# A change to a kernel

A Trainium2 kernel in raw Bass. Each change is traced through the code before it is run; then its result is given, and at the end why.

## The inputs

From the reference program:

~~~python
D_MODEL = 2048
BATCH = 1
SEQ = 256
DEPTH = 1
HEAD_DIM = 128
N_ATTN_HEADS = 8
ATTN_WIDTH = N_ATTN_HEADS * HEAD_DIM
N_CONV_GROUPS = 8
CONV_CH = N_CONV_GROUPS * HEAD_DIM
MIX_WIDTH = ATTN_WIDTH + CONV_CH
IN_COLS = 3 * ATTN_WIDTH + 2 * CONV_CH
CONV_K = 31
MOBA_BLOCK = 256
MOBA_TOPK = 3
Q_CHUNK = 128
D_FF = -(-8 * D_MODEL // (3 * 256)) * 256
N_MOD = 6
RMS_EPS = 1e-6
LN_EPS = 1e-5
NEG_INF = -1e30
CHUNK = 64
N_META = 16
D_ATTN = D_MODEL // 2
ATTN_HEADS = D_ATTN // HEAD_DIM
POOL_WINDOWS = (2, 4, 8, 16)
N_POOL_GROUPS = len(POOL_WINDOWS)
D_POOL = D_MODEL // 2
POOL_GROUP_DIM = D_POOL // N_POOL_GROUPS
D_FF_2 = 11 * D_MODEL // 4
CONV_WIDTH = 3
Q_BLOCK = 128
EPS = 1e-6
SPLIT_SIZES = (D_ATTN, D_ATTN, D_ATTN, ATTN_HEADS, D_POOL, D_MODEL, D_MODEL)
SPLIT_IDX = tuple(int(i) for i in np.cumsum(SPLIT_SIZES)[:-1])
D_IN = sum(SPLIT_SIZES)
F_OFF = 3 * D_ATTN
_drawn_inputs = setup_inputs
def setup_inputs(seed=0):
    out = dict(first_inputs(seed))
    for name, value in second_inputs(seed + 1).items():
        if name != "x":
            out[name + "_2"] = value
    return out
def setup_inputs(seed=0):
    import zlib
    import numpy as np
    out = dict(_drawn_inputs(seed))
    spreads = {}
    factors = {'mix_pre_g': 7.378,
     'mix_post_g': 7.185,
     'conv_b': 4.908,
     'conv_ln_g': 7.377,
     'conv_ln_b': 8.0,
     'ffn_pre_g': 5.957,
     'ffn_post_g': 7.903,
     'mix_pre_g_2': 3.217,
     'mix_post_g_2': 11.642,
     'ffn_pre_g_2': 9.057,
     'ffn_conv_b_2': 21.383,
     'ffn_post_g_2': 65.15}
    for name, (base, spread) in spreads.items():
        noise = np.random.default_rng([zlib.crc32(name.encode()), seed]).standard_normal(out[name].shape)
        drawn = base * np.exp(spread * noise) if base else spread * noise
        out[name] = __import__('jax').numpy.asarray(drawn.astype(out[name].dtype))
    for name, factor in factors.items():
        out[name] = (out[name] * factor).astype(out[name].dtype)
    return out
~~~

## The kernel

This version passes the check below. Parts that the changes do not touch are left out, as marked.

~~~python
import numpy as np
import concourse.bass as bass
from concourse import mybir
from contextlib import ExitStack, contextmanager
D = 2048
KT = D // 128
SEQ, META = 256, 16
ALL = SEQ + META
LIVE0 = META - 2
LIVE = ALL - LIVE0
HD, HEADS = 128, 8
DA = HD * HEADS
AT = DA // 128
# ... lines 14 to 19 left out
SCALE = HD ** -0.5
NEG = -1e30
RING = 4
LEAD = 3
QT = LIVE // 3
QW = (128, 256, 272)
QO = (0, 128, 384)
QSUM = sum(QW)
# ... lines 28 to 38 left out
ADA_RING = 3
# ... lines 40 to 45 left out
ADA_ADDED = range(9, 22, 2)
# ... lines 47 to 49 left out
SB, ST = slice(META, ALL), slice(LIVE0, ALL)
SF = slice(META, ALL + 2)
ROW = 320
class Count:
    def __init__(self, start=0):
        self.c, self.i, self.per, self.c0 = start, None, 0, 0
    def enter(self, i, per):
        self.i, self.per, self.c0 = i, per, self.c
    def leave(self, trips):
        assert self.c - self.c0 == self.per, (self.c - self.c0, self.per)
        self.c, self.i = self.c0 + self.per * trips, None
    def at(self, mult=1, add=0):
        base = self.c * mult + add
        return base if self.i is None or not self.per else self.i * (self.per * mult) + base
    def div(self, d, mult, add):
        base = (self.c // d) * mult + add
        if self.i is None or not self.per:
            return base
        assert self.per % d == 0
        return self.i * (self.per // d * mult) + base
    def mod(self, d):
        assert self.i is None or self.per % d == 0
        return self.c % d
    def next(self, n=1, mult=1, add=0):
        self.c += n
        return self.at(mult, add)
# ... lines 76 to 88 left out
def loop(eng, trips, *counts):
    flat = []
    for c, per in counts:
        if isinstance(c, Banks):
            flat += [(c.had[0], (per + 1) // 2), (c.had[1], per // 2)]
        else:
            flat.append((c, per))
    counts = flat
    with eng.Fori(0, trips) as i:
        for c, per in counts:
            c.enter(i, per)
        yield i
    for c, _ in counts:
        c.leave(trips)
def ds(start, size=1):
    return bass.ds(start, size)
def build(nc, tokens, params, conv_taps, f_bias, ada_first, ada_w, w_in, w_out, w_gate, w_up, w_down, w_in_2, w_f_2,
# ... lines 106 to 109 left out
    with ctx:
        base = (nc.sbuf_base + 31) // 32 * 32
        sizes = dict(raw=RING * 4096, hi=RING * 4096, lo=RING * 4096, xt=KT * ALL * 4,
                     hhi=20480, hlo=20736, r1=20480, r2=37888, r3=32768)
# ... lines 114 to 118 left out
        def place(name, reg, off, shape, dt=f32):
            n = 4
            for s in shape[1:]:
                n *= s
            spans = {"hhi": ("hhi", "hlo")}.get(reg, (reg,))
            assert off + n <= sum(sizes[r] for r in spans), name
            return nc.alloc_sbuf_tensor_at(name, shape, dt, offset=base + region[reg] + off, align_bytes=4)
        def rows(name, reg, off, n, dt=f32r):
            assert off + 4 * (ROW * (n - 1) + ALL + 2) <= sizes[reg] + 256, name
            return nc.alloc_sbuf_tensor_at(name, [128, n, ROW], dt, offset=base + region[reg] + off, align_bytes=4)
        def sb(name, shape, dt=f32):
            return ctx.enter_context(nc.sbuf_tensor(name, shape, dt))
        def sem(name):
            return ctx.enter_context(nc.semaphore(name))
# ... lines 133 to 138 left out
        h_hi = [rows(f"h_hi{n}", "hhi", off, KT) for n, off in enumerate((184, 192, 192))]
        h_lo = [rows(f"h_lo{n}", "hlo", off, KT) for n, off in enumerate((184, 192, 192))]
        h_whole_hi, h_whole_lo = rows("h_whole_hi", "hhi", 128, KT), rows("h_whole_lo", "hlo", 128, KT)
        ada_pre = place("ada_pre", "r3", 0, [128, 4, D])
        rows_pre = place("rows_pre", "r2", 0, [128, 2, 512])
# ... lines 144 to 146 left out
        y1 = rows("y1", "hhi", 128, KT, f32)
        c_hi = rows("c_hi", "hlo", 128, AT)
        c_lo = rows("c_lo", "hlo", 128 + AT * ROW * 4, AT)
        m_hi = rows("m_hi", "r1", 248, KT)[:, :, 0:LIVE]
        u2 = place("u2", "r1", 0, [128, AT, META + ALL])
        a1_hi = place("a1_hi", "r2", 192, [128, AT, SEQ], f32r)
        a1_lo = place("a1_lo", "r2", 8384, [128, AT, SEQ], f32r)
        qkv1 = place("qkv1", "r2", 16640, [128, 3, 2, SEQ])
        sm1 = place("sm1", "r2", 22784, [128, 2 * SEQ])
        v_t1 = place("v_t1", "r2", 24832, [128, 2, 128])
        p_t1 = place("p_t1", "r2", 25856, [128, 384])
        sq_pair = [place(f"sq_pair{n}", reg, off, [128, 2, 2, SUM_W[n]])
                   for n, (reg, off) in enumerate((("r1", 0), ("r2", 27200), ("r3", 4352), ("r2", 29248)))]
        sq_sum = [place(f"sq_sum{n}", reg, off, [128, 2, SUM_W[n]])
                  for n, (reg, off) in enumerate((("r1", 4096), ("r2", 31296), ("r3", 0), ("r2", 33344)))]
        sq = place("sq", "r2", 28672, [128, 2, SEQ])
        sq_four = place("sq_four", "r2", 4096, [128, 4, 4, SEQ])
        sq_all = place("sq_all", "r2", 20480, [128, 4, SEQ])
        sq2 = place("sq2", "r3", 29856, [128, 2, LIVE])
        x_t = place("x_t", "r3", 8448, [128, 2, D])
        hid_hi_b = place("hid_hi_b", "r3", 192, [128, 4, SEQ], f32r)
        hid_lo_b = place("hid_lo_b", "r3", 4288, [128, 4, SEQ], f32r)
        tg = place("tg", "r2", 20992, [128, 4, LIVE])
        tu = place("tu", "r2", 25120, [128, 4, LIVE])
        us = place("us", "r2", 20992, [128, 8, LIVE])
        sigg = place("sigg", "r2", 30720, [128, 2, SEQ])
        cvb = place("cvb", "r2", 32768, [128, SEQ])
        a_hi = place("a_hi", "r2", 0, [128, AT, ALL], f32r)
        a_lo = place("a_lo", "r2", AT * ALL * 4, [128, AT, ALL], f32r)
        y2 = place("y2", "r2", 0, [128, KT, ALL])
        m_lo = rows("m_lo", "r2", 2 * AT * ALL * 4 + 248, KT)[:, :, 0:LIVE]
        hid = place("hid", "r2", 0, [128, 4, SEQ])
        sg = place("sg", "r2", 4096, [128, 4, SEQ])
        va = place("va", "r2", 8192, [128, 4, SEQ])
        hid_hi = place("hid_hi", "r2", 12480, [128, 4, SEQ], f32r)
        hid_lo = place("hid_lo", "r2", 16576, [128, 4, SEQ], f32r)
        qkv = place("qkv", "r2", 17408, [128, 3, 2, ALL])
        sm = place("sm", "r2", 23936, [128, QSUM])
        v_t = place("v_t", "r2", 26560, [128, 3, 128])
        p_t = place("p_t", "r2", 28096, [128, 6 * QT])
        win = place("win", "r2", 34048, [128, 2, META + ALL])
        ada_raw = place("ada_raw", "r3", 0, [128, ADA_RING, D])
        acc = place("acc", "r3", ADA_RING * 8192, [128, D])
        rows_sb = place("rows_sb", "r3", ADA_RING * 8192, [128, 2, 512])
        pl_hi = rows("pl_hi", "r3", 248, AT)[:, :, 0:LIVE]
        pl_lo = rows("pl_lo", "r3", AT * ROW * 4 + 248, AT)[:, :, 0:LIVE]
# ... lines 193 to 201 stand in the diff
        cwt = sb("cwt", [128, AT, CONV_K])
        ident = sb("ident", [128, 128])
# ... lines 204 to 209 stand in the diff
        spread = sb("spread", [128, 128])
        stat = sb("stat", [128, ALL])
# ... lines 212 to 218 stand in the diff
        col = sb("col", [128, 2, 3])
        bank = ctx.enter_context(nc.psum_tensor("bank", [128, 8, 512], f32))
        B_S, B_N, B_P, B_V = 4, 5, 6, 7
        adab, ccol, pscale = pcol[:, 0, 0:96], pcol[:, 0, 96:112], pcol[:, 0, 112:120]
        g_mix1, g_mixp1, g_ffn1, g_ffnp1 = (pcol[:, 1, 16 * n:16 * n + 16] for n in range(4))
# ... lines 224 to 227 left out
        N_U, N_GA, N_GP = 12, 16, 24
# ... lines 229 to 235 left out
        consts = sem("consts")
# ... lines 237 to 266 left out
        shift_hi = sem("shift_hi")
        gate_ready, gate_sig = sem("gate_ready"), sem("gate_sig")
        qkv_ready, u_ready, f_scaled = sem("qkv_ready"), sem("u_ready"), sem("f_scaled")
        tapped = sem("tapped")
        y_zero, acc_zero = sem("y_zero"), sem("acc_zero")
        conv_step = sem("conv_step")
        mu_sum, cen_ready = sem("mu_sum"), sem("cen_ready")
        ln_term, ln_silu = sem("ln_term"), sem("ln_silu")
        mix_hi, mix_ready = sem("mix_hi"), sem("mix_ready")
        sel_ready = sem("sel_ready")
        s_done = sem("s_done")
        v_done = sem("v_done")
        soft = sem("soft")
        p_masked = sem("p_masked")
        v_copied, p_exp = sem("v_copied"), sem("p_exp")
        p_ready = sem("p_ready")
        pt_done, pt_copied = sem("pt_done"), sem("pt_copied")
        o_done = sem("o_done")
        o_hi, o_lo = sem("o_hi"), sem("o_lo")
        hid_ready = sem("hid_ready")
        hid_hi_ready, hid_lo_ready = sem("hid_hi_ready"), sem("hid_lo_ready")
        tap_ready = sem("tap_ready")
        tap_next = sem("tap_next")
        gelu_ready = sem("gelu_ready")
# ... lines 291 to 297 stand in the diff
        m_ready, m_hi_ready, m_lo_ready = sem("m_ready"), sem("m_hi_ready"), sem("m_lo_ready")
        x_turned, x_copied, y_turned = sem("x_turned"), sem("x_copied"), sem("y_turned")
        out_ready = sem("out_ready")
        stored = sem("stored")
        block = ctx.enter_context(nc.Block())
        def fp(ap):
            return ap.bitcast(f32)
        def both(b):
            return bank[:, b, :].rearrange("p (o n) -> p o n", o=2)
        def two(row, width):
            return row[:, 0:width].rearrange("p (a n) -> p a n", a=1).to_broadcast([128, 2, width])
        @block.sync
        def _(sp):
            halves = Count()
            def half(src):
                slot = halves.mod(RING)
                sp.wait_ge(lo_ready, halves.at(1, 1))
                sp.dma_start(raw[:, slot].rearrange("p t n -> p (t n)"), src).then_inc(raw_loaded[slot], 16)
                halves.next()
            def block(w, q, n):
                return w[ds(q, 1), ds(n, 1)].rearrange("a b p m -> p (a b m)")
# ... lines 319 to 348 left out
            with loop(sp, 4, (halves, 12)) as i:
# ... lines 350 to 354 left out
            def ffn(gate, up, up0, down, ups_at_once):
# ... lines 356 to 361 left out
                with loop(sp, NCHUNK - 2, (halves, 24)) as i:
# ... lines 363 to 382 left out
            with loop(sp, 3, (halves, 16)) as i:
# ... lines 384 to 390 left out
            with loop(sp, 7, (halves, 12)) as i:
                this = sp.snap(i)
                ga = sp.snap(i + 1 + N_GA)
                gp = sp.snap(i + 1 + N_GP)
# ... lines 395 to 397 left out
                k_tiles(w_in_2, gp)
                k_tiles(w_attn_o_2, nxt, 2)
            k_tiles(w_pool_o_2, 7, 2)
            with loop(sp, 4, (halves, 8)) as i:
# ... lines 402 to 405 left out
            for m, (c, t) in enumerate(TURNS):
# ... lines 407 to 411 left out
        def _(gp):
            gp.memset(ident[:, :], 0.0).then_inc(consts, 1)
            gp.memset(ones[:, :], 1.0).then_inc(consts, 1)
            gp.memset(eps[:, 0:1], 1e-6).then_inc(consts, 1)
            gp.memset(eps[:, 1:2], 1e-5).then_inc(consts, 1)
            gp.wait_ge(consts, 4)
            gp.affine_select(out=ident[:, :], in_=ident[:, :], compare_op=ALU.not_equal, fill=1.0,
                             base=0, pattern=[[-1, 128]], channel_multiplier=1).then_inc(consts, 1)
            gp.memset(mask[:, :], 0.0).then_inc(consts, 1)
            gp.wait_ge(consts, 6)
            m = mask[:, 0:512].rearrange("p (j k) -> p j k", j=2)
            gp.affine_select(out=m, in_=m, compare_op=ALU.is_ge, fill=NEG, base=0,
                             pattern=[[128, 2], [-1, SEQ]], channel_multiplier=1).then_inc(consts, 1)
            def ada_load(a):
                slot, (part, kt) = ADA_SLOT[a], ADA_ROW[a]
                before = [b for b in range(a) if ADA_SLOT[b] == slot]
                if before:
                    gp.wait_ge(ada_used, before[-1] + 1)
                gp.dma_start(ada_raw[:, slot], ada_w[128 * kt:128 * kt + 128, (part - 2) * D:(part - 1) * D])\
                  .then_inc(ada_loaded[slot], 16)
            gp.memset(spread[:, :], 0.0).then_inc(spread_ready, 1)
            gp.wait_ge(spread_ready, 1)
            for g in range(4):
                gp.memset(spread[32 * g:32 * g + 1, :], 1.0).then_inc(spread_ready, 1)
            gp.wait_ge(ada_sum, 8)
# ... lines 437 to 440 left out
            gp.wait_ge(spread_ready, 5)
            gp.wait_ge(mod_ready, 3)
            gp.memset(acc[:, :], 0.0).then_inc(acc_zero, 1)
            gp.wait_ge(acc_zero, 1)
            gp.wait_ge(h_ready, 3 * KT)
            gp.memset(y[:, :, SB], 0.0).then_inc(y_zero, 1)
# ... lines 447 to 467 stand in the diff
        def _(act):
            halves, done, banks = Count(), Count(RING), Banks()
            def convert():
                if halves.i is None and halves.c >= HALVES:
                    return
                slot = halves.mod(RING)
                act.wait_ge(raw_loaded[slot], halves.div(RING, 16, 16))
                act.wait_ge(half_used, halves.at(1, 1))
                act.activation(w_hi[:, slot], raw[:, slot], ACT.Copy).then_inc(hi_ready, 1)
# ... lines 477 to 497 left out
            sqs, terms = Count(), Count()
            def square(src, cols, kt):
                if sqs.c >= 2:
                    act.wait_ge(sq_used, sqs.at(1, -1))
                act.activation(sq[:, kt % 2, 0:cols.stop - cols.start], src[:, kt, cols], ACT.Square)\
                   .then_inc(sq_ready, 1)
                sqs.next()
            def squares(src, cols, n=KT, ready=None):
                for kt in range(n):
                    if ready is not None:
                        act.wait_ge(ready[0], ready[1].next())
                    square(src, cols, kt)
            def root(width, n=D, ready=None):
# ... lines 511 to 514 left out
                act.activation(stat[:, 0:width], bank[:, B_N, 0:width], ACT.Sqrt, scale=1.0 / n,
                               bias=eps[:, 0:1] if n == D else eps[:, 1:2]).then_inc(root_ready, 1)
            def col_sqrt(step):
                n, w = SUM_COLS[step]
                act.wait_ge(sum_ready, step + 1)
                act.activation(col[0:w, 0, 0:n], bank[0:w, B_N, 0:n], ACT.Sqrt, scale=1.0 / D, bias=eps[0:w, 0:1])\
                   .then_inc(col_root, 1)
            def pair_square(step, j, src, added=None):
# ... lines 523 to 526 left out
                act.activation(sq_pair[step][:, j % 2], src, ACT.Square).then_inc(pair_squared, 1)
            def scale_y(dst, src, kt, gain):
                return act.activation(dst, src, ACT.Copy, scale=gain[:, kt:kt + 1])
            def warm_root():
                act.activation(warm[:, :], eps[:, 0:1], ACT.Sqrt)
            def next_h(step, squared, cols, gain):
                width = cols.stop - cols.start
                for q in range(4):
                    for p in (2 * q, 2 * q + 1):
                        act.wait_ge(x_ready, 8 * step + p + 1)
                        for kt in (2 * p, 2 * p + 1):
                            act.activation(h_hi[step][:, kt, cols], xt[:, kt, cols], ACT.Copy, scale=gain[:, kt:kt + 1])\
# ... lines 539 to 545 left out
                act.activation(stat[:, 0:width], bank[:, B_N, 0:width], ACT.Copy).then_inc(quads_copied, 1)
                root(width, ready=(quads_total, step + 1))
            def h_tile(kt, cols, shift=None):
                act.wait_ge(term_ready, terms.next())
                if shift is None:
                    act.activation(h1_hi[:, kt, :], y[:, kt, cols], ACT.Copy).then_inc(h_hi_ready, 1)
                else:
                    act.activation(h1_hi[:, kt, :], y[:, kt, cols], ACT.Identity,
                                   bias=shift[:, kt:kt + 1]).then_inc(h_hi_ready, 1)
            cens = Count()
            def copy_rows(n, b):
                act.activation(rows_sb[:, n % 2], bank[:, b, :], ACT.Copy).then_inc(row_copied, 1)
            def copy_first(q, second):
                act.wait_ge(pre_used, 4 + 8 * q + 4 + 4 * second)
                act.activation(rows_pre[:, second], bank[:, B_V if second else B_P, :], ACT.Copy).then_inc(row_copied, 1)
# ... lines 561 to 567 left out
            act.wait_ge(consts, 5)
# ... lines 569 to 600 left out
            def exps(sm, tiles, v_parts):
                act.wait_ge(v_done, vs.next())
                for dst, src in v_parts:
                    act.activation(dst, src, ACT.Copy).then_inc(v_copied, 1)
                act.wait_ge(p_masked, masked.next())
                for rows, o, w, j in tiles:
                    act.activation(sm[0:rows, o:o + w], sm[0:rows, o:o + w], ACT.Exp, bias=mx[0:rows, j:j + 1],
                                   accum_out=rs[0:rows, j:j + 1]).then_inc(p_exp, 1)
            def copy_pt(parts):
                act.wait_ge(pt_done, pts.next())
                for dst, src in parts:
                    act.activation(dst, src, ACT.Copy).then_inc(pt_copied, 1)
            def round_out(a_hi, head, width):
                act.wait_ge(o_done, outs.next())
                act.activation(a_hi[:, ds(head), 0:width], bank[:, B_P:B_P + 1, 0:width], ACT.Copy).then_inc(o_hi, 1)
# ... lines 616 to 630 left out
            def heads1(pair, last=False):
                for n in range(12):
# ... lines 633 to 643 left out
                    if n in (5, 8, 11):
                        g = n // 4 - 1 + n // 11
                        act.wait_ge(half_used, done.next(4))
                        act.activation(qkv1[:, g], both(g), ACT.Copy).then_inc(bank_free[g], 1)
# ... lines 648 to 656 left out
            for n in range(32):
# ... lines 658 to 662 left out
                if n < 2:
                    for t in range(4 * n, 4 * n + 4):
                        act.wait_ge(ln_term, t + 1)
                        act.activation(cv[:, t, :], cv[:, t, :], ACT.Silu, bias=lnb[:, t:t + 1]).then_inc(ln_silu, 1)
                        act.wait_ge(ln_silu, t + 1)
                        act.activation(c_hi[:, t, SB], cv[:, t, :], ACT.Copy).then_inc(mix_hi, 1)
# ... lines 669 to 697 left out
            def late_gate(b, t):
                for o in range(2):
                    act.wait_ge(bank_free[b + o], banks.read)
                    act.activation(sg[:, t + o], tg[:, t + o, 0:SEQ], ACT.Silu, bias=tg[:, t + o, SEQ:SEQ + 1]).then_inc(gate_ready, 1)
            def hid_round(t, hi=hid_hi):
                for o in range(2):
                    act.wait_ge(hid_ready, hids.next())
                    act.activation(hi[:, t + o], hid[:, t + o], ACT.Copy).then_inc(hid_hi_ready, 1)
# ... lines 706 to 730 left out
            def up1(i, b, t, hi=hid_hi):
                for o in range(2):
                    act.wait_ge(bank_free[b + o], banks.read)
                    act.activation(hi[:, t + o], hid[:, t + o], ACT.Copy).then_inc(hid_hi_ready, 1)
            def tap(dst, slot, i, b, t, first):
                for o in range(2):
                    ch = i * 4 + (t + o + first)
                    act.wait_ge(bank_free[b + o], banks.read)
                    act.activation(dst[:, t + o:t + o + 1, :], us[:, slot + o:slot + o + 1, 0:SEQ], ACT.Identity,
                                   scale=pcol[:, 4, ds(ch)], bias=pcol[:, 3, ds(ch)]).then_inc(tap_ready, 1)
# ... lines 741 to 751 left out
            def ffn(first, gate, up, step, n_taps, gain, with_ada):
# ... lines 753 to 760 left out
                with loop(act, 8, (halves, 24), (done, 24), (banks, 8), (hids, n_taps // 2), (taps, n_taps)) as i:
# ... lines 762 to 772 left out
                def copy_x(m):
                    c, t = TURNS[m]
                    act.wait_ge(x_turned, m + 1)
                    act.activation(x_t[:, t, 512 * c:512 * c + 512], bank[:, X_BANKS[m % 3], :], ACT.Copy)\
# ... lines 777 to 812 left out
            def forget_gates(step):
                if step == 0:
                    act.wait_ge(f_scaled, 1)
                    act.activation(lf[1][:, 256:], lf[1][:, 256:], ACT.Identity, bias=bf[:, :]).then_inc(f_step, 1)
                else:
                    act.wait_ge(f_step, step)
                if step == 1:
                    act.activation(sc_in[:, :], lf[1][:, 256:], ACT.Abs).then_inc(f_step, 1)
                if step == 2:
                    act.activation(sc_in[:, :], sc_in[:, :], ACT.Exp, scale=-1.0).then_inc(f_step, 1)
                if step == 3:
                    act.activation(sc_in[:, :], sc_in[:, :], ACT.Ln, bias=1.0).then_inc(f_step, 1)
            every = slice(0, ALL)
            attend2 = lambda n, pair: attend(
                n, pair, sm, [(QT, QO[j], QW[j], j) for j in range(3)],
                [(v_t[:, 0:2, :], quarters(B_V, 2)), (v_t[0:META, 2, :], bank[0:META, B_V, 256:384])],
                [(p_t[:, 0:5 * QT], bank[:, B_P, 0:5 * QT]),
                 (p_t[0:META, 5 * QT:6 * QT], bank[0:META, B_V, 384:384 + QT])], a_hi, LIVE)
            def biased(n, body):
                b = banks.close()
                for o in range(2):
                    act.wait_ge(bank_free[b + o], banks.read)
                    if n < 3:
                        dst, bias = qkv[:, n, o:o + 1, every if n else ST], b_qkv[:, ds(body * 2 + (AT * n + o))]
                        act.activation(dst, dst, ACT.Identity, bias=bias).then_inc(qkv_ready, 1)
                    else:
                        dst, bias = u2[:, ds(body * 2 + o), META:], b_u[:, ds(body * 2 + o)]
                        act.activation(dst, dst, ACT.Identity, bias=bias).then_inc(u_ready, 1)
# ... lines 841 to 845 left out
            convert()
            done.next(2)
            for step in range(4):
                forget_gates(step)
            for n in (2, 3):
                for _ in range(4):
# ... lines 852 to 861 stand in the diff
                    attend2(n, pair)
                    if n in (11, 14):
                        d_round(pair * 2 + n // 14, n // 14)
                    if n in (5, 8, 12, 15):
                        done.next(4)
                        biased((5, 8, 12, 15).index(n), body)
            ds_made = Count()
            def d_round(t, slot):
                act.wait_ge(d_ready, ds_made.next())
                act.activation(d_hi[:, ds(t)], sq2[:, slot:slot + 1, 0:LIVE], ACT.Copy).then_inc(d_hi_ready, 1)
            with loop(act, 3, (halves, 16), (done, 16), (banks, 4), (vs, 2), (masked, 2), (pts, 2), (outs, 2), (ds_made, 2)) as i:
                heads2(i + 1, i)
            ms = Count()
            def gate(dst, bias, tile):
                b = banks.close()
                for o in range(2):
                    act.wait_ge(bank_free[b + o], banks.read)
                    act.activation(dst[:, o:o + 1], dst[:, o:o + 1], ACT.Sigmoid,
                                   bias=bias[:, ds(tile + o)]).then_inc(gate_sig, 1)
# ... lines 881 to 889 left out
            for g in range(4):
# ... lines 891 to 895 left out
                for o in range(2):
                    t = 2 * g + o
                    act.activation(pl_hi[:, t], bank[:, b + o, 0:LIVE], ACT.Copy, scale=pscale[:, t:t + 1])\
# ... lines 899 to 903 left out
            for (b, read), dst, bias in zip(gates, (ga_s, gp_s), (b_ga, b_gp)):
                for o in range(2):
                    act.wait_ge(bank_free[b + o], read)
                    act.activation(dst[:, o:o + 1], dst[:, o:o + 1], ACT.Sigmoid, bias=bias[:, o:o + 1])\
# ... lines 908 to 911 left out
            def mix(body):
                skip(2, 1)
                for o in range(2):
                    act.wait_ge(m_ready, ms.next())
                    act.activation(m_hi[:, ds(body * 2 + o)], gp_s[:, o:o + 1], ACT.Copy).then_inc(m_hi_ready, 1)
            with loop(act, 7, (halves, 12), (done, 12), (banks, 4), (ms, 2)) as i:
# ... lines 918 to 925 left out
            added = Count(2 * 8)
# ... lines 927 to 934 left out
            def out_scaled(b, tile):
                for o in range(2):
                    act.activation(y2[:, ds(tile + o), ST], bank[:, b + o:b + o + 1, 0:LIVE], ACT.Copy,
                                   scale=g_mixp2[:, ds(tile + o)]).then_inc(bank_free[b + o], 1)
            warm_root()
            with loop(act, 3, (halves, 8), (done, 8), (banks, 2), (added, 2)) as i:
# ... lines 941 to 949 left out
        def _(dve):
            halves, done, banks = Count(), Count(RING), Banks()
            def convert():
# ... lines 953 to 956 left out
                dve.tensor_tensor(w_lo[:, slot], raw[:, slot], fp(w_hi[:, slot]), ALU.subtract).then_inc(lo_ready, 1)
# ... lines 958 to 1011 left out
            def next_x(step, src, cols, h_cols=None, gain=None, late=()):
# ... lines 1013 to 1024 left out
                for q in range(4):
# ... lines 1026 to 1030 left out
                    for p in pairs:
                        dve.wait_ge(y_normed, 8 * step + p + 1)
                        dve.tensor_tensor(xt[:, 2 * p:2 * p + 2, cols], xt[:, 2 * p:2 * p + 2, cols],
                                          src[:, 2 * p:2 * p + 2, cols], ALU.add).then_inc(x_ready, 1)
# ... lines 1035 to 1086 left out
            steps = Count(1)
            def conv(t, first, last):
                def u(j):
                    return upad[:, ds(t), j:j + SEQ]
                w = lambda j: cwt[:, ds(t), j]
                dst = (cv[:, ds(t), :], cvb[:, :].rearrange("p (a n) -> p a n", a=1))
                for j in range(first, last):
# ... lines 1094 to 1097 left out
                    if j == 0:
                        op = dve.tensor_scalar(dst[0], u(0), w(0), cb[:, ds(t)], ALU.mult, ALU.add)
# ... lines 1100 to 1108 left out
            rows, slot_loads = Count(3 * KT - len(ADA_ADDED)), [Count() for _ in range(ADA_RING)]
            for a in range(3 * KT - len(ADA_ADDED)):
                slot_loads[ADA_SLOT[a]].next()
            def ada_row(dst, slot, kt, first=False):
                dve.wait_ge(ada_loaded[slot], slot_loads[slot].next(1, 16))
                dve.wait_ge(ada_used, rows.at())
                if first:
                    op = dve.tensor_scalar(dst[:, :], ada_raw[:, slot], cact[:, kt:kt + 1], None, ALU.mult)
                else:
                    op = dve.scalar_tensor_tensor(out=dst[:, :], in0=ada_raw[:, slot], scalar=cact[:, ds(kt)],
                                                  in1=dst[:, :], op0=ALU.mult, op1=ALU.add)
                op.then_inc(ada_used, 1)
                rows.next()
# ... lines 1122 to 1140 left out
                    conv_ops(4)
            for n in range(8):
                convert()
                conv_ops(5)
            dve.wait_ge(half_used, done.next(8))
            gated(1, 3)
# ... lines 1147 to 1152 stand in the diff
                dve.wait_ge(soft, soft_n.next(len(parts)))
                for o, w, j in tiles:
                    dve.reduce_max(mx[0:rows, j:j + 1], sm[0:rows, o:o + w], AX.X).then_inc(soft, 1)
                dve.wait_ge(soft, soft_n.next(len(tiles)))
                n = len(tiles)
                dve.tensor_scalar(mx[0:rows, 0:n], mx[0:rows, 0:n], -1.0, None, ALU.mult).then_inc(p_masked, 1)
            def softmax_norm(sm, tiles, rows):
                n = len(tiles)
                dve.wait_ge(p_exp, exped.next(n))
                dve.reciprocal(rs[0:rows, 0:n], rs[0:rows, 0:n]).then_inc(soft, 1)
                dve.wait_ge(soft, soft_n.next())
                for o, w, j in tiles:
                    dve.tensor_scalar(sm[0:rows, o:o + w], sm[0:rows, o:o + w], rs[0:rows, j:j + 1], None, ALU.mult)\
                       .then_inc(p_ready, 1)
            def out_rest(a_hi, a_lo, head, width):
                dve.wait_ge(o_hi, outs.next())
                dve.tensor_tensor(a_lo[:, ds(head), 0:width], bank[:, B_P:B_P + 1, 0:width],
                                  fp(a_hi[:, ds(head), 0:width]), ALU.subtract).then_inc(o_lo, 1)
            def attend(n, pair, sm, parts, tiles, rows, a_hi, a_lo, width):
                if n in (5, 9):
                    out_rest(a_hi, a_lo, pair * 2 + n // 9, width)
                if n in (1, 5):
                    softmax_max(sm, parts, tiles, rows)
                if n in (3, 7):
                    softmax_norm(sm, tiles, rows)
            attend1 = lambda n, pair: attend(n, pair, sm1, [(0, 512, bank[:, B_S, :])], [(0, SEQ, 0), (SEQ, SEQ, 1)],
                                             128, a1_hi, a1_lo, SEQ)
            for body in range(4):
                for n in range(12):
# ... lines 1182 to 1184 left out
                    if body == 0 and n == 11:
# ... lines 1186 to 1188 left out
                        dve.wait_ge(consts, 7)
# ... lines 1190 to 1192 left out
                    if body == 3 and n == 7:
# ... lines 1194 to 1196 left out
                        for t in range(AT):
                            dve.tensor_tensor(cv[:, t, :], cv[:, t, :], stat[:, 0:SEQ], ALU.subtract).then_inc(cen_ready, 1)
# ... lines 1199 to 1205 left out
            for n in range(32):
# ... lines 1207 to 1213 left out
                if n in (1, 2):
                    for t in range(4 * n - 4, 4 * n):
                        dve.wait_ge(mix_hi, t + 1)
                        dve.tensor_tensor(c_lo[:, t, SB], cv[:, t, :], fp(c_hi[:, t, SB]), ALU.subtract)\
# ... lines 1218 to 1223 left out
                if n == 13:
                    dve.memset(rstd2[:, SEQ:SEQ + 2], 1.0).then_inc(shift_hi, 1)
                    dve.memset(fp(h_hi[0][:, :, ALL + 1:ALL + 2]), 0.0).then_inc(shift_hi, 1)
                    dve.memset(fp(h_lo[0][:, :, ALL + 1:ALL + 2]), 0.0).then_inc(shift_hi, 1)
                    dve.wait_ge(shift_hi, 4)
                    dve.tensor_tensor(h_lo[0][:, :, ALL:ALL + 1], mod[:, 3].rearrange("p (t a) -> p t a", a=1),
                                      fp(h_hi[0][:, :, ALL:ALL + 1]), ALU.subtract).then_inc(shift_hi, 1)
# ... lines 1231 to 1247 left out
            hids, taps, nexts, gelus, gates, made = (Count() for _ in range(6))
            def scaled(dst, src, width, first=0, rows=128):
                return dve.tensor_tensor(dst, src, rstd2[0:rows, first:first + width].rearrange("p (a n) -> p a n", a=1),
# ... lines 1251 to 1336 left out
            def more_taps(dst, slot, i, b, t, first, meanwhile=None):
# ... lines 1338 to 1342 left out
                for k in (1, 2):
                    for o in range(2):
# ... lines 1345 to 1349 left out
                        dve.scalar_tensor_tensor(out=dst[:, t + o:t + o + 1, :], in0=us[:, slot + o:slot + o + 1, k:k + SEQ],
                                                 scalar=pcol[:, 4 + k, ds(ch)], in1=dst[:, t + o:t + o + 1, :],
# ... lines 1352 to 1364 left out
            def ffn(first, gate, up, n_taps, with_ada, step):
# ... lines 1366 to 1370 left out
                with loop(dve, 8, (halves, 24), (done, 24), (banks, 8), (hids, 4), (taps, 2 * n_taps),
                          (nexts, 2 * n_taps), (gelus, n_taps), (made, 2 * n_taps), (rows, 2 * with_ada),
# ... lines 1373 to 1396 left out
            def projected(n, body):
                b = banks.close()
                first = 0 if n else LIVE0
                for o in range(2):
                    dst = qkv[:, n, o:o + 1, first:] if n < 3 else u2[:, ds(body * 2 + o), META:]
# ... lines 1402 to 1411 left out
            dve.tensor_tensor(lf[1][:, 256:], bank[0:HEADS, B_N, 0:ALL], rstd2[0:HEADS, :], ALU.mult).then_inc(f_scaled, 1)
# ... lines 1413 to 1417 left out
            dve.scalar_tensor_tensor(out=lf[0][:, 256:], in0=lf[1][:, 256:], scalar=0.0, in1=sc_in[:, :],
                                     op0=ALU.min, op1=ALU.subtract).then_inc(scan, 1)
            for n in range(9):
                dve.wait_ge(scan, n + 1)
                a, b, s = lf[n % 2], lf[(n + 1) % 2], 1 << n
                dve.tensor_tensor(b[:, 256:], a[:, 256:], a[:, 256 - s:256 + ALL - s], ALU.add).then_inc(scan, 1)
# ... lines 1424 to 1437 stand in the diff
            for _ in range(2):
# ... lines 1439 to 1445 stand in the diff
                w = WINDOWS[t // 2]
                last, s = u2[:, t, :], 1
                dve.wait_ge(u_ready, t // 2 * 2 + 2)
                k = 0
                while s < w:
# ... lines 1451 to 1461 left out
                full = slice(META + LIVE0, META + ALL)
                args = dict(op0=ALU.mult, op1=ALU.subtract)
                if LIVE0 + 1 < w:
                    dve.scalar_tensor_tensor(out=sq2[:, t % 2, 0:1], in0=last[:, full.start:full.start + 1],
                                             scalar=1.0 / (LIVE0 + 1), in1=u2[:, t, full.start:full.start + 1], **args)\
# ... lines 1467 to 1474 left out
            def d_rest(t):
                dve.wait_ge(d_hi_ready, t + 1)
                dve.tensor_tensor(d_lo[:, t], sq2[:, t % 2, 0:LIVE], fp(d_hi[:, t]), ALU.subtract).then_inc(d_lo_ready, 1)
# ... lines 1478 to 1488 left out
            sigs = Count()
            def gated_by(dst):
                dve.wait_ge(half_used, done.next(4))
                b = banks.close()
                for o in range(2):
                    scaled(dst[:, o:o + 1], bank[:, b + o:b + o + 1, 0:LIVE], LIVE, LIVE0).then_inc(bank_free[b + o], 1)
# ... lines 1495 to 1512 left out
            for g in range(4):
                b = banks.close()
                for o in range(2):
                    t = 2 * g + o
                    dve.wait_ge(pl_hi_ready, t + 1)
                    dve.scalar_tensor_tensor(out=pl_lo[:, t], in0=bank[:, b + o, 0:LIVE], scalar=pscale[:, t:t + 1],
                                             in1=fp(pl_hi[:, t]), op0=ALU.mult, op1=ALU.subtract)\
# ... lines 1520 to 1529 left out
            ms = Count()
            def mix(body):
# ... lines 1532 to 1539 left out
                for o in range(2):
                    dve.wait_ge(m_hi_ready, ms.next())
                    t = ds(body * 2 + o)
                    dve.tensor_tensor(m_lo[:, t], gp_s[:, o:o + 1], fp(m_hi[:, t]), ALU.subtract).then_inc(m_lo_ready, 1)
# ... lines 1544 to 1586 left out
        def _(pe):
# ... lines 1588 to 1617 left out
            sqs = Count()
# ... lines 1619 to 1625 left out
            def ada_products(rows, slot, kt, b):
                for g in range(4):
                    mm = pe.matmul(bank[32 * g:32 * g + 32, b, :], cact[:, kt:kt + 1].to_broadcast([128, 32]),
                                   rows[:, slot, 512 * g:512 * g + 512], start=kt == 0, stop=kt == KT - 1)
# ... lines 1630 to 1634 left out
            def turn_rows(n, b):
                pe.wait_ge(row_copied, n + 7)
                for j in range(4):
                    mm = pe.matmul(bank[:, b, 496 + j:512:4], rows_sb[:, n % 2, 128 * j:128 * j + 128], ident[:, 0:128:32],
                                   start=True, stop=True)
                mm.then_inc(ada_sum, 1)
            def keep_busy(n):
                for _ in range(n):
                    pe.matmul(bank[:, B_V, :], ident[:, :], pcol[:, 3:7, :].rearrange("p a n -> p (a n)"),
                              start=True, stop=True)
            pe.wait_ge(consts, 5)
            pe.wait_ge(cact_ready, 1)
            def piece(i):
# ... lines 1648 to 1651 left out
                for r in range(4):
                    kt = 4 * pc + r
                    mm = pe.matmul(bank[32 * r:32 * r + 32, B_V if second else B_P, :],
                                   cact[:, kt:kt + 1].to_broadcast([128, 32]), ada_pre[:, i % 4, 512 * r:512 * r + 512],
# ... lines 1656 to 1703 left out
            for n in range(8):
                if n == 1:
                    pe.wait_ge(ag_up, 3)
                if n:
                    ada_row(ada, B_N)
                    ada += 1
                if n == 0:
                    pe.wait_ge(ag_sig, 1)
# ... lines 1712 to 1718 stand in the diff
                        mm = pe.matmul(dst, lhs, rhs, start=m == 0, stop=m == len(mats) - 1)
                mm.then_inc(s_done, 1)
                for dst, src in v_parts:
                    mm = pe.transpose(dst, src, ident[:, :])
                mm.then_inc(v_done, 1)
            def turn_p(n_tiles, parts):
                pe.wait_ge(p_ready, probs_n.next(n_tiles))
                for dst, src in parts:
                    rows = src.shape[0]
                    mm = pe.transpose(dst, src, ident[0:rows, 0:rows])
                mm.then_inc(pt_done, 1)
            def weigh(n_pt, n_v, parts):
                pe.wait_ge(pt_copied, ptc.next(n_pt))
                pe.wait_ge(v_copied, vtc.next(n_v))
                for m, (dst, v, p) in enumerate(parts):
                    mm = pe.matmul(dst, v, p, start=m == 0, stop=m == len(parts) - 1)
                mm.then_inc(o_done, 1)
            B = lambda b, lo, hi, rows=128: bank[0:rows, b, lo:hi]
            def attend1(n, v_ready):
                q, k, v = (lambda o, j=j: qkv1[:, j, o, :] for j in range(3))
                def head(o):
                    scores([[(B(B_S, 256 * j, 256 * j + 256), q(o)[:, 128 * j:128 * j + 128], k(o))] for j in range(2)],
                           [(B(B_V, 128 * t, 128 * t + 128), v(o)[:, 128 * t:128 * t + 128]) for t in range(2)])
                if n == 1:
                    pe.wait_ge(bank_free[2], v_ready)
                    head(0)
# ... lines 1745 to 1750 left out
                if n == 5:
                    head(1)
            used = [banks.had[b // 2].at(1, 1) for b in range(4)]
            def half_one(b, x_hi, x_lo, kts, first, last, free=None):
# ... lines 1755 to 1761 left out
                for k, kt in enumerate(kts):
# ... lines 1763 to 1800 left out
            for n, (j, q) in enumerate(W_OUT_ORDER):
# ... lines 1802 to 1852 left out
            def turn(b, src, c, t):
                for k in range(4):
                    mm = pe.transpose(bank[:, b, 128 * k:128 * k + 128],
                                      src[:, 4 * c + k, META + 128 * t:META + 128 * t + 128], ident[:, :])
# ... lines 1857 to 1894 left out
            downs = Count()
            def ffn(step, squared, sq_cols, with_ada):
# ... lines 1897 to 1918 left out
                with loop(pe, 8, (halves, 24), (banks, 8), (downs, 4)):
# ... lines 1920 to 1941 left out
                    for m in range(3):
                        turn_x(m)
                pair_sums(step + 1, (pair_squared, 8 * step + 16))
            ffn(0, y, SB, True)
            every, narrow = slice(0, ALL), slice(0, LIVE)
# ... lines 1947 to 1958 stand in the diff
                    pe.wait_ge(qkv_ready, biases.next(6))
                    head(0)
                if n in (4, 8):
                    P = lambda j, k, w=128: sm[0:QT, QO[j] + 128 * k:QO[j] + 128 * k + w]
                    turn_p(3, [(B(B_P, 0, QT), P(0, 0)), (B(B_P, QT, 2 * QT), P(1, 0)),
                               (B(B_P, 2 * QT, 3 * QT), P(2, 0)), (B(B_P, 3 * QT, 4 * QT), P(1, 1)),
                               (B(B_P, 4 * QT, 5 * QT), P(2, 1)), (B(B_V, 384, 384 + QT, META), P(2, 2, META))])
                if n in (5, 9):
                    weigh(2, 2, [(B(B_P, 0, LIVE), v_t[:, 0, :], p_t[:, 0:3 * QT]),
                                 (B(B_P, QT, LIVE), v_t[:, 1, :], p_t[:, 3 * QT:5 * QT]),
                                 (B(B_P, 2 * QT, LIVE), v_t[0:META, 2, :], p_t[0:META, 5 * QT:6 * QT])])
                if n == 5:
                    head(1)
            two_groups(1, ST, y, every, every)
            pe.wait_ge(root_ready, 4)
            for q in range(2):
                half(lambda kt: h_hi[1][:, kt, every], lambda kt: h_lo[1][:, kt, every], range(8 * q, 8 * q + 8), ALL,
# ... lines 1976 to 1983 stand in the diff
            def pool_part(h, g):
                slot = halves.mod(RING)
                if g == 0:
                    pe.wait_ge(lo_ready, halves.at(1, RING + 1))
                    pe.wait_ge(d_lo_ready, 4 * h + 4)
# ... lines 1989 to 2014 left out
            pe.wait_ge(o_lo, 2 * HEADS)
            product(a_hi, a_lo, narrow, AT)
            with loop(pe, 7, (halves, 12), (banks, 4)):
# ... lines 2018 to 2024 left out
            with loop(pe, 3, (halves, 8), (banks, 2)):
# ... lines 2026 to 2030 left out
            for kind in TURN_ORDER[3:]:
                m, turned[kind] = turned[kind], turned[kind] + 1
                if kind == "x":
# ... lines 2034 to 2045 left out
def laid_out(a):
# ... lines 2047 to 2050 left out
    f0, u0 = 3 * DA, 3 * DA + HEADS
# ... lines 2052 to 2060 left out
    return dict(
        tokens=tokens.reshape(128, KT * ALL), params=cols,
        conv_taps=a["conv_w"].reshape(CONV_K, AT, 128).transpose(2, 1, 0),
        f_bias=b_in_2[f0:u0].reshape(HEADS, 1), ada_first=first_parts(a["ada_w"]), ada_w=a["ada_w"][:, 2 * D:],
# ... lines 2065 to 2084 left out
~~~

## The check

Each version is built for the chip and then run in the instruction-level simulator with its race detector on. The run must end, and the outputs must be finite and agree with the reference within bounds. A version can fail by a data race, a semaphore race, a deadlock, NaN or inf, wrong values, a read of memory that it has not written, or a refusal by the build. The simulator fills memory that was never written with NaN and refuses most reads of bytes that still belong to an earlier tile. The race detector takes semaphore waits and drains, with what follows from them, as order. Queue order serves between TensorE's matmuls and transposes, except in the row-tile case below; on another engine it does not order a compute instruction's write after an earlier compute instruction's read, whatever the distance. It also counts as data races, when nothing orders them, two engines on one PSUM bank and 32-partition quadrant, reads included; two matmuls from different row tiles of one tiling mode into one bank and quadrant; and two Pool instructions in which different Q7 cores both read or both write the same 16 partitions, the cores being counted from each operand's start partition. A wait on an engine's compute instruction covers its earlier compute instructions. Most reads of SBUF or PSUM bytes last written under another tensor's name are refused, padding included.

## Change 1, to the kernel above

~~~diff
--- before.py
+++ after.py
@@ -193,9 +193,9 @@
         d_hi, d_lo = pl_hi, pl_lo
         lf = [place(f"lf{n}", "r3", 20480 + n * 2112, [HEADS, 256 + ALL]) for n in range(2)]
         sc_in = place("sc_in", "r3", 20480 + 4224, [HEADS, ALL])
-        rel = [lf[0][:, 0:128], lf[0][:, 128:384], place("rel2", "r2", 34048, [HEADS, ALL])[:, :]]
-        rel_hi = place("rel_hi", "r3", 24608, [HEADS, QSUM], f32r)
-        rel_lo = place("rel_lo", "r3", 24608 + 4 * QSUM, [HEADS, QSUM], f32r)
+        rel = place("rel", "r3", 24608, [HEADS, QSUM])
+        bias_odd = place("bias_odd", "r3", 24608 + 4 * QSUM, [128, QSUM])
+        rel_rows = nc.dram_tensor("rel_rows", (HEADS, QSUM), f32, kind="Internal").ap()
         ga_s = place("ga_s", "r3", 20480, [128, 2, LIVE])
         gp_s = place("gp_s", "r3", 20480 + 2064, [128, 2, LIVE])
         pcol = sb("pcol", [128, 7, 128])
@@ -204,6 +204,7 @@
         ones = sb("ones", [128, 128])
         eps = sb("eps", [128, 2])
         mask = sb("mask", [128, QSUM])
+        mask_even = mask
         rstd = sb("rstd", [128, ALL])
         rstd2 = sb("rstd2", [128, ALL])
         warm = sb("warm", [128, 1])
@@ -212,7 +213,6 @@
         mod = sb("mod", [128, MODS, KT])
         cact = sb("cact", [128, KT])
         coef = sb("coef", [128, 4, KT])
-        sel = sb("sel", [HEADS, 2, QT], f32r)
         bf = sb("bf", [HEADS, 1])
         mx = sb("mx", [128, 3])
         rs = sb("rs", [128, 3])
@@ -291,7 +291,8 @@
         f_step = sem("f_step")
         scan = sem("scan")
         pads = sem("pads")
-        rel_ready, rel_hi_ready, rel_lo_ready = sem("rel_ready"), sem("rel_hi_ready"), sem("rel_lo_ready")
+        rel_ready, rel_stored, bias_made = sem("rel_ready"), sem("rel_stored"), sem("bias_made")
+        bias_loaded = [sem(f"bias_loaded{n}") for n in range(2)]
         win_step = sem("win_step")
         d_ready, d_hi_ready, d_lo_ready = sem("d_ready"), sem("d_hi_ready"), sem("d_lo_ready")
         pl_hi_ready, pool_done = sem("pl_hi_ready"), sem("pool_done")
@@ -447,21 +448,23 @@
             for a in range(3 * KT + 2, 4 * KT):
                 ada_load(a)
             gp.wait_ge(quads_summed, 2)
-            gp.memset(mask[:, :], 0.0).then_inc(consts, 1)
             gp.memset(u2[:, :, 0:META], 0.0).then_inc(pads, 1)
             gp.memset(lf[0][:, 0:256], 0.0).then_inc(pads, 1)
             gp.memset(lf[1][:, 0:256], 0.0).then_inc(pads, 1)
-            gp.wait_ge(consts, 8)
-            for j in range(3):
-                m = mask[0:QT, QO[j]:QO[j] + QW[j]]
-                gp.affine_select(out=m, in_=m, compare_op=ALU.is_ge, fill=NEG, base=LIVE0 + QT * j,
-                                 pattern=[[-1, QW[j]]], channel_multiplier=1).then_inc(consts, 1)
-            gp.wait_ge(consts, 11)
-            with loop(gp, 4) as i:
-                gp.wait_ge(s_done, i * 2 + HEADS)
-                for o in range(2):
-                    gp.tensor_copy(sel[:, o, :], ident[0:HEADS, ds(i * 2 + o)].to_broadcast([HEADS, QT]))\
-                      .then_inc(sel_ready, 1)
+            gp.wait_ge(rel_ready, 3)
+            gp.dma_start(rel_rows, rel[:, :]).then_inc(rel_stored, 16)
+            gp.wait_ge(rel_stored, 16)
+            with loop(gp, HEADS // 2) as i:
+                for o, bias in enumerate((mask, bias_odd)):
+                    gp.wait_ge(p_masked, i * 2 + HEADS - 1 + o)
+                    gp.dma_start(bias[0:QT, :], rel_rows[ds(i * 2 + o)].partition_broadcast(QT))\
+                      .then_inc(bias_loaded[o], 16)
+                for o, bias in enumerate((mask, bias_odd)):
+                    gp.wait_ge(bias_loaded[o], i * 16 + 16)
+                    for j in range(3):
+                        m = bias[0:QT, QO[j]:QO[j] + QW[j]]
+                        gp.affine_select(out=m, in_=m, compare_op=ALU.is_ge, fill=NEG, base=LIVE0 + QT * j,
+                                         pattern=[[-1, QW[j]]], channel_multiplier=1).then_inc(bias_made, 1)
             gp.wait_ge(h_ready, 5 * KT)
             gp.memset(y[:, :, SB], 0.0).then_inc(y_zero, 1)
         @block.scalar
@@ -852,10 +855,6 @@
                     convert()
                 done.next(4)
                 biased(n, 0)
-                if n == 2:
-                    act.wait_ge(rel_ready, 3)
-                    for j in range(3):
-                        act.activation(rel_hi[:, QO[j]:QO[j] + QW[j]], rel[j], ACT.Copy).then_inc(rel_hi_ready, 1)
             def heads2(body, pair):
                 for n in range(16):
                     convert()
@@ -1147,6 +1146,10 @@
             scored, soft_n, exped, outs = (Count() for _ in range(4))
             def softmax_max(sm, parts, tiles, rows):
                 dve.wait_ge(s_done, scored.next())
+                head = scored.c - 1 - HEADS
+                if head >= 0:
+                    dve.wait_ge(bias_made, 3 * head + 3)
+                mask = bias_odd if head > 0 and head % 2 else mask_even
                 for o, w, src in parts:
                     dve.scalar_tensor_tensor(out=sm[0:rows, o:o + w], in0=src, scalar=SCALE, in1=mask[0:rows, o:o + w],
                                              op0=ALU.mult, op1=ALU.add).then_inc(soft, 1)
@@ -1424,14 +1427,10 @@
             for j in range(3):
                 ref = 256 + LIVE0 + QT * (j + 1) - 1
                 dve.wait_ge(scan, 10)
-                dve.tensor_scalar(rel[j], lf[1][:, 256:256 + QW[j]], lf[1][:, ref:ref + 1], -1.0 / SCALE,
+                dve.tensor_scalar(rel[:, QO[j]:QO[j] + QW[j]], lf[1][:, 256:256 + QW[j]], lf[1][:, ref:ref + 1], -1.0,
                                   ALU.subtract, ALU.mult).then_inc(rel_ready, 1)
             for _ in range(2):
                 convert()
-            for j in range(3):
-                dve.wait_ge(rel_hi_ready, j + 1)
-                dve.tensor_tensor(rel_lo[:, QO[j]:QO[j] + QW[j]], rel[j], fp(rel_hi[:, QO[j]:QO[j] + QW[j]]), ALU.subtract)\
-                   .then_inc(rel_lo_ready, 1)
             attend2 = lambda n, pair: attend(
                 n, pair, sm, [(0, 384, bank[0:QT, B_S, 0:384]), (384, 272, bank[0:QT, B_N, 0:272])],
                 [(QO[j], QW[j], j) for j in range(3)], QT, a_hi, a_lo, LIVE)
@@ -1439,7 +1438,6 @@
                 convert()
             dve.wait_ge(half_used, done.next(4))
             projected(3, 0)
-            dve.wait_ge(consts, 11)
             n_win = 0
             def window(t):
                 nonlocal n_win
@@ -1712,7 +1710,7 @@
                 if n == 4:
                     pe.wait_ge(ag_up, 1)
                 opened(n // 4, n % 4)
-            probs_n, ptc, vtc, sels = Count(), Count(), Count(), Count()
+            probs_n, ptc, vtc = Count(), Count(), Count()
             def scores(tiles, v_parts):
                 for n, mats in enumerate(tiles):
                     for m, (dst, lhs, rhs) in enumerate(mats):
@@ -1947,12 +1945,9 @@
             biases = Count()
             def attend2(n):
                 def head(o):
-                    pe.wait_ge(sel_ready, sels.next())
                     q, k, v = (qkv[:, j, o, :] for j in range(3))
                     dst = (B(B_S, 0, 128, QT), B(B_S, 128, 384, QT), B(B_N, 0, 272, QT))
-                    scores([[(dst[j], q[:, LIVE0 + QT * j:LIVE0 + QT * j + QT], k[:, 0:QW[j]]),
-                             (dst[j], sel[:, o, :], rel_hi[:, QO[j]:QO[j] + QW[j]]),
-                             (dst[j], sel[:, o, :], rel_lo[:, QO[j]:QO[j] + QW[j]])] for j in range(3)],
+                    scores([[(dst[j], q[:, LIVE0 + QT * j:LIVE0 + QT * j + QT], k[:, 0:QW[j]])] for j in range(3)],
                            [(B(B_V, 128 * t, 128 * t + 128, min(128, ALL - 128 * t)),
                              v[:, 128 * t:min(128 * t + 128, ALL)]) for t in range(3)])
                 if n == 1:
@@ -1976,8 +1971,7 @@
                      q == 0, q == 1, fixed=B_N)
             for _ in range(2):
                 product(h_hi[1], h_lo[1], every)
-            pe.wait_ge(rel_lo_ready, 3)
-            with loop(pe, 3, (halves, 16), (banks, 4), (sels, 2), (probs_n, 6), (ptc, 4), (vtc, 4), (biases, 6)):
+            with loop(pe, 3, (halves, 16), (banks, 4), (probs_n, 6), (ptc, 4), (vtc, 4), (biases, 6)):
                 for n in range(16):
                     attend2(n)
                     quarter(n % 4, h_hi[1], h_lo[1], every if n >= 4 else ST)
~~~

### Trace

1. The diff, hunk by hunk.
- Placements: `rel` becomes one tensor in r3 at 24608, [8, 656]. `bias_odd` follows it, [128, 656]. `rel_rows` is new in DRAM. `rel_hi`, `rel_lo` and `rel2` go.
- `mask_even` is a second Python name for `mask`; `sel` goes.
- Semaphores `rel_stored`, `bias_made` and `bias_loaded[0..1]` replace `rel_hi_ready` and `rel_lo_ready`.
- Pool: stores `rel`, broadcasts each head's row to 86 partitions, applies `affine_select`. The mask memset and the `sel` copies go.
- ACT: the rounding into `rel_hi` goes.
- DVE: `softmax_max` waits on `bias_made` and picks a bias tensor. `rel` is written with factor -1.0. The `rel_lo` loop and `wait_ge(consts, 11)` go.
- PE: `sels`, the `sel_ready` wait, the two bias products per tile and the `rel_lo_ready` wait go.

2. Sizes. ALL = 272, LIVE0 = 14, LIVE = 258, QT = 86, QSUM = 656. `rel` takes 656 * 4 = 2624 bytes, r3 24608 to 27232. `bias_odd` takes 27232 to 29856, and `sq2` starts at 29856, so those two touch without overlap. `sq2` ends at 29856 + 2064 = 31920, inside 32768.

3. What lies below 27232 in r3? `lf[0]` has 528 columns, 2112 bytes, 20480 to 22592. `lf[1]` runs from 22592 to 24704. `sc_in` runs from 24704 to 25792. So `rel` at 24608 overlaps `sc_in` and also the last 96 bytes of `lf[1]`, that is columns 504 to 527, on the same partitions 0 to 7.

4. Is the `sc_in` overlap ordered? The DVE op reading `sc_in` is the `scalar_tensor_tensor` that increments `scan` first. The rel loop has `dve.wait_ge(scan, 10)`, so that read is complete before `rel` is written. That overlap closes.

5. Is the `lf[1]` overlap harmless? The scan runs n = 0..8 with `b = lf[(n + 1) % 2]`; at n = 8 the destination is `lf[1]`, so the final sums stand in `lf[1]`. The rel loop by hand:
- j = 0 reads columns 256 to 383 and ref = 256 + 14 + 86 - 1 = 355. It writes `rel[:, 0:128]`, bytes 24608 to 25120. Its first 24 elements land on `lf[1]` columns 504 to 527.
- j = 1 reads `lf[1][:, 256:512]`, ref 441. Columns 504 to 511 are bytes 24608 to 24640, just written by j = 0 as `rel`. It writes bytes 25120 to 26144.
- j = 2 reads columns 256 to 527 with ref = 527. All of 504 to 527, the reference included, are j = 0's values.

6. Does a wait stand between j = 0's write and j = 1's read? The only one is `dve.wait_ge(scan, 10)`, already met before j = 0. The increments on `rel_ready` are not awaited by DVE between the trips. The Trainium skill's VectorE page says the DRAIN does not make a same-engine read after a write safe without a semaphore. Hence the write and the read of bytes 24608 to 24640 have no order. The earlier layout put `rel[0]` and `rel[1]` in `lf[0]` and `rel2` in r2, and wrote offset 24608 only from ACT after `wait_ge(rel_ready, 3)`. That removed wait protected exactly this overlap.

7. Would it also be wrong if ordered? Yes: the bytes were last written under the name `rel`, and are read under `lf1`. The values would be rel differences instead of cumulative sums, so the reference column for the third query tile is wrong. The same instruction at j = 1 thus meets both a missing order and a foreign name.

8. Is `head` in `softmax_max` right inside a loop? `scored.c` is static and would repeat under `Fori`. On DVE, `window(t)` takes `WINDOWS[t // 2]` and `while s < w` in Python, and ACT's `d_round` for those tiles sits inside the pairs. This points to an unrolled pair loop on DVE; the driving lines are left out. If so, heads 0..7 wait 3, 6, ..., 24 and alternate `mask`, `bias_odd`.

9. Pool waits. With i = 0 the waits are `p_masked` 7 and 8. A wait of 7 does not cover attend1's last head, but `gp.wait_ge(rel_ready, 3)` covers all earlier DVE work, including that head's reads of `mask`. With i = 1 they are 9 and 10: head 0 and head 1 are masked before their buffers are reloaded. With i = 3 they are 13 and 14, heads 4 and 5. Six selects per trip give `bias_made` 6, 12, 18, 24. Head 2 needs 9, made after `p_masked` 10, which needs only 6; no cycle.

10. Can `bias_loaded` be met early? Each buffer has its own semaphore, with 16 per load and one load in flight: 16, 32, 48, 64. The store is awaited with `rel_stored` 16 before the broadcasts read DRAM. The selects of one trip write disjoint columns 0:128, 128:384 and 384:656 in place.

11. Removed PE waits. `sel_ready` followed earlier `s_done` counts, but bank reuse for B_S and B_N still needs the previous softmax reads to finish; `turn_p` waits on `p_ready`, which follows them on DVE before the second head. The single product per tile has `start` and `stop` both true. The scale agrees: the bias was divided by SCALE before the product, and now -1.0 is added after scaling.

12. Weighing: the one certain fault is `rel` laid over the tail of `lf[1]`, first met at j = 1 of the rel loop. DVE reads bytes its preceding instruction writes, with no satisfied-later wait between. The foreign name and wrong sums come from the same read and rank behind the missing order. The forecast is a data race on r3 bytes 24608 to 24640, with a refused read as the nearest alternative.

Verdict before the run: it fails with a data race (chance of passing: 4 in 100).

### Result

The version failed with a data race.

~~~text
RaceCondition: Single-core race (core 0)
READ(lf1_119) without proper synchronization with prior op WRITE(rel_121) which is DVE instruction #1152, but this READ is only synchronized with DVE instructions through #1151.
Prior Instruction I-6097 : DVE TensorScalarPtr wait:S[scan]>=10 out=[dt.float32@rel_121_set:[[656, 8], [1, 128]]] in=[dt.float32@lf1_119_set+256:[[528, 8], [1, 128]], dt.float32@lf1_119_set+355:[[528, 8], [1, 1]], -1] op0=AluOpType.subtract reverse0=False op1=AluOpType.mult reverse1=False apply_transpose=False is_tensor_scalar_addr=False is_scalar_tensor_tensor=False is_tensor_tensor_scan=False negate_second_output=False  update:S[rel_ready]++1
Current Instruction I-6099 : DVE TensorScalarPtr wait:S[scan]>=10 out=[dt.float32@rel_121_set+128:[[656, 8], [1, 256]]] in=[dt.float32@lf1_119_set+256:[[528, 8], [1, 256]], dt.float32@lf1_119_set+441:[[528, 8], [1, 1]], -1] op0=AluOpType.subtract reverse0=False op1=AluOpType.mult reverse1=False apply_transpose=False is_tensor_scalar_addr=False is_scalar_tensor_tensor=False is_tensor_tensor_scan=False negate_second_output=False  update:S[rel_ready]++1
~~~

## Trying a fix

Steps 5 and 6 found it: I-6097 writes `rel[:, 0:128]` from r3 24608, and I-6099 reads `lf1` columns 256 to 511, whose columns 504 to 511 lie there. A wait alone would leave the values wrong; `rel` needs bytes outside `lf[1]`.

~~~diff
--- before.py
+++ after.py
@@ -194,5 +194,5 @@
         lf = [place(f"lf{n}", "r3", 20480 + n * 2112, [HEADS, 256 + ALL]) for n in range(2)]
         sc_in = place("sc_in", "r3", 20480 + 4224, [HEADS, ALL])
-        rel = place("rel", "r3", 24608, [HEADS, QSUM])
+        rel = place("rel", "r3", 24608 + 4 * QSUM, [HEADS, QSUM])
         bias_odd = place("bias_odd", "r3", 24608 + 4 * QSUM, [128, QSUM])
         rel_rows = nc.dram_tensor("rel_rows", (HEADS, QSUM), f32, kind="Internal").ap()
~~~

`rel` now takes r3 27232 to 29856, clear of `lf[1]`, `sc_in` and `sq2`. It shares those bytes with `bias_odd`, but Pool waits for `rel_stored` 16 before any broadcast writes there, and each broadcast fills all columns of the 86 partitions before a select or DVE reads them. The risks left are a hidden reader of `acc` in that range, the pair loop on DVE that is not printed, and waits lost with `consts` 11. Chance of passing: 83 in 100.

The patched version passed the check.

The run confirms that moving `rel` clears the overlap with `lf[1]`; the patched version was not run on a chip. The patch cures the fault by placement, adds no wait and keeps the whole change. `rel` now shares its bytes with `bias_odd`, which is safe because Pool waits for `rel_stored` at 16 before the first broadcast. The pass does not show the left-out pair loop on DVE, nor test the dropped `consts` wait alone.

## Why change 1 failed

The rule, which the Trainium skill's VectorE page supports, is that a DVE read of bytes that an earlier DVE instruction wrote needs a wait that covers the write, or an explicit drain. Before the change no such pair arose between the trips of the `rel` loop: the differences went to `lf[0]` and r2, which the later trips do not read.

A chip would be harmed whichever way the race falls, since j = 2 reads overwritten columns. A wrong reference alone shifts a whole row and cancels in the softmax, but in the third query tile the bias for keys 248 to 271 is corrupted individually, and the queries from 248 on see such keys. In the second tile the select fills keys 248 to 255 with `NEG`, so what j = 1 reads there does not reach the output. This was not run on a chip.

The trace in hindsight. The forecast was right. Steps 3, 5 and 6 decided it, and they hold: the 96-byte overlap, the j = 1 read of columns 504 to 511, and the lack of a wait after j = 0.

Step 7's foreign-name read and wrong sums come from the same overlap. The patched version has neither, since `rel` no longer touches `lf[1]`.

Step 8 inferred an unrolled DVE loop whose driving lines are left out. The patch does not touch that part, so the pass fits steps 8 and 9 but does not show the loop itself.

To carry over. When a tensor is placed by hand, or its writer changes, compare its byte range with everything that its producing loop still reads. No trip may write bytes whose old values a later trip needs, and a wait does not bring those values back. Where a later instruction is meant to read the new values, it needs a wait that covers the write, or on the same engine an explicit drain, even on one VectorE queue.
